# A change to a kernel

A Trainium2 kernel in raw Bass. Each change is traced through the code before it is run; then its result is given, and at the end why.

## The inputs

From the reference program:

~~~python
D_MODEL = 1024
BATCH = 1
SEQ = 256
DEPTH = 2
CONV_WIDTH = D_MODEL // 2
CONV_GROUPS = 8
CONV_KERNEL = 31
N_HEADS = 8
HEAD_DIM = 64
N_KV_HEADS = 2
GQA = N_HEADS // N_KV_HEADS
ATTN_WIDTH = N_HEADS * HEAD_DIM
KV_WIDTH = N_KV_HEADS * HEAD_DIM
MIX_WIDTH = CONV_WIDTH + ATTN_WIDTH
N_BRANCH = 3
IN_WIDTH = 2 * CONV_WIDTH + ATTN_WIDTH + 6 * KV_WIDTH + N_HEADS * N_BRANCH
CMP_BLOCK = 32
CMP_STRIDE = 16
CMP_HIDDEN = 256
SEL_BLOCK = 64
SEL_TOPK = 8
WINDOW = 512
Q_BLOCK = 128
FORCE_BONUS = 1e4
NEG_INF = -1e30
D_FF = 2816
N_EXPERTS = 8
TOP_K = 2
D_FF_EXPERT = 3584
N_DENSE = (DEPTH + 1) // 2
N_MOE = DEPTH // 2
EPS = 1e-6
kernel_name = "hymba_conformer_nsa_moe_block"
_drawn_inputs = setup_inputs
def setup_inputs(seed: int = 0) -> dict:
    key = jax.random.key(seed)
    ks = jax.random.split(key, 32)
    def nrm(k, shape, scale):
        return jax.random.normal(k, shape, jnp.float32) * scale
    L, Dh = DEPTH, HEAD_DIM
    return {
        "x": nrm(ks[0], (BATCH, SEQ, D_MODEL), 1.0),
        "attn_norm_g": 1.0 + nrm(ks[1], (L, D_MODEL), 0.02),
        "w_in": nrm(ks[2], (L, D_MODEL, IN_WIDTH), D_MODEL ** -0.5),
        "conv_dw_w": nrm(ks[3], (L, CONV_KERNEL, CONV_WIDTH), CONV_KERNEL ** -0.5),
        "conv_dw_b": nrm(ks[4], (L, CONV_WIDTH), 0.02),
        "conv_ln_g": 1.0 + nrm(ks[5], (L, CONV_WIDTH), 0.02),
        "conv_ln_b": nrm(ks[6], (L, CONV_WIDTH), 0.02),
        "q_norm_g": 1.0 + nrm(ks[7], (L, Dh), 0.02),
        "k_norm_g": 1.0 + nrm(ks[8], (L, N_BRANCH, Dh), 0.02),
        "cmp_pos_k": nrm(ks[9], (L, CMP_BLOCK, Dh), 0.1),
        "cmp_pos_v": nrm(ks[10], (L, CMP_BLOCK, Dh), 0.1),
        "cmp_k_w1": nrm(ks[11], (L, CMP_BLOCK * Dh, CMP_HIDDEN), (CMP_BLOCK * Dh) ** -0.5),
        "cmp_k_b1": nrm(ks[12], (L, CMP_HIDDEN), 0.02),
        "cmp_k_w2": nrm(ks[13], (L, CMP_HIDDEN, Dh), CMP_HIDDEN ** -0.5),
        "cmp_k_b2": nrm(ks[14], (L, Dh), 0.02),
        "cmp_v_w1": nrm(ks[15], (L, CMP_BLOCK * Dh, CMP_HIDDEN), (CMP_BLOCK * Dh) ** -0.5),
        "cmp_v_b1": nrm(ks[16], (L, CMP_HIDDEN), 0.02),
        "cmp_v_w2": nrm(ks[17], (L, CMP_HIDDEN, Dh), CMP_HIDDEN ** -0.5),
        "cmp_v_b2": nrm(ks[18], (L, Dh), 0.02),
        "w_out": nrm(ks[19], (L, MIX_WIDTH, D_MODEL), MIX_WIDTH ** -0.5),
        "ffn_norm_g": 1.0 + nrm(ks[20], (L, D_MODEL), 0.02),
        "dense_w1": nrm(ks[21], (N_DENSE, D_MODEL, D_FF), D_MODEL ** -0.5),
        "dense_w3": nrm(ks[22], (N_DENSE, D_MODEL, D_FF), D_MODEL ** -0.5),
        "dense_w2": nrm(ks[23], (N_DENSE, D_FF, D_MODEL), D_FF ** -0.5),
        "router_w": nrm(ks[24], (N_MOE, D_MODEL, N_EXPERTS), D_MODEL ** -0.5),
        "moe_w1": nrm(ks[25], (N_MOE, N_EXPERTS, D_MODEL, D_FF_EXPERT), D_MODEL ** -0.5),
        "moe_w3": nrm(ks[26], (N_MOE, N_EXPERTS, D_MODEL, D_FF_EXPERT), D_MODEL ** -0.5),
        "moe_w2": nrm(ks[27], (N_MOE, N_EXPERTS, D_FF_EXPERT, D_MODEL), D_FF_EXPERT ** -0.5),
    }
def setup_inputs(seed=0):
    import zlib
    import numpy as np
    out = dict(_drawn_inputs(seed))
    spreads = {}
    factors = {'q_norm_g': 2.689,
     'k_norm_g': 4.149,
     'cmp_pos_k': 3.113,
     'cmp_k_b1': 8.0,
     'cmp_k_b2': 6.557,
     'cmp_v_b1': 2.822,
     'cmp_v_b2': 3.737}
    for name, (base, spread) in spreads.items():
        noise = np.random.default_rng([zlib.crc32(name.encode()), seed]).standard_normal(out[name].shape)
        drawn = base * np.exp(spread * noise) if base else spread * noise
        out[name] = __import__('jax').numpy.asarray(drawn.astype(out[name].dtype))
    for name, factor in factors.items():
        out[name] = (out[name] * factor).astype(out[name].dtype)
    return out
~~~

## The kernel

This version passes the check below. Parts that the changes do not touch are left out, as marked.

~~~python
from contextlib import ExitStack
import concourse.bass as bass
from concourse import mybir
P = 128
BANK = 512
ALU = mybir.AluOpType
ACT = mybir.ActivationFunctionType
F32 = mybir.dt.float32
F32R = mybir.dt.float32r
I32 = mybir.dt.int32
AX_X = mybir.AxisListType.X
NEG = -1e30
EPS = 1e-6
def hymba_trunk(nc, x, w_in, cmp_k_w1, cmp_v_w1, w_out, dense_w1, dense_w3, dense_w2,
                moe_w1, moe_w3, moe_w2, small, rows, router, out):
    S, D = x.shape
    L = w_in.shape[0]
    CONV = w_out.shape[1] // 2
    HD, KV, G = 64, 2, 4
# ... lines 20 to 24 left out
    MC = CPAD + NCMP
    HID = cmp_k_w1.shape[2]
    FD = dense_w1.shape[1]
# ... lines 28 to 33 stand in the diff
    ZA = w_in.shape[2] - 2 * CONV
    AW = H * HD
    KC0, VC0, KS0, VS0, KW0, VW0, GL0 = [AW + i * KV * HD for i in range(7)]
# ... lines 37 to 39 left out
    assert NT == 2 and NH == 2 and S <= 512 and FE % BANK == 0 and FD % P == 0 and L == 2
    sizes = [("attn_g", KD), ("ffn_g", KD), ("conv_w", CC * TAPS), ("conv_b", CC), ("ln_g", CC), ("ln_b", CC),
# ... lines 42 to 53 left out
    for l in range(L):
# ... lines 55 to 75 left out
    CHUNK = tuple(sum(SUBS[:c]) for c in range(BLOCKS))
# ... lines 77 to 103 left out
        return ((0, 1),) if lanes is SHARED else tuple((n,) for n in range(len(lanes)))
# ... lines 105 to 171 left out
    with ctx:
        def sb(name, shape, dt=F32):
            return ctx.enter_context(nc.sbuf_tensor(name, shape, dt))
        def sem(name):
            return ctx.enter_context(nc.semaphore(name))
# ... lines 177 to 183 left out
        x_sb = sb("x_sb", [P, NT, D])
        hn = sb("hn", [P, NT, D])
# ... lines 186 to 189 left out
        ident = sb("ident", [P, P])
        before = sb("before", [P, P])
        ones = sb("ones", [P, P])
# ... lines 193 to 200 left out
        rms = sb("rms", [P, 2])
# ... lines 202 to 211 left out
        tie = sb("tie", [P, E])
# ... lines 213 to 287 left out
        h_rows = sb_e("h_rows", [P, NT, D])
# ... lines 289 to 295 left out
        key, rank, room, extra = sb_e("key", [P, E]), sb_e("rank", [P, E]), sb_e("room", [P, E]), sb_e("extra", [P, E])
# ... lines 297 to 303 left out
        bank = [ctx.enter_context(nc.psum_tensor(f"bank{b}", [P, BANK], F32)) for b in range(8)]
# ... lines 305 to 311 left out
        ss_ready, ms_ready, rms_ready, hn_ready = sem("ss_ready"), sem("ms_ready"), sem("rms_ready"), sem("hn_ready")
        hT_psum, hT_ready = sem("hT_psum"), sem("hT_ready")
# ... lines 314 to 338 left out
        wo_psum, x_ready = sem("wo_psum"), sem("x_ready")
        w_hi_ready, w_lo_ready, w_used = sem("w_hi_ready"), sem("w_lo_ready"), sem("w_used")
        hTs_hi, hTs_ready = sem("hTs_hi"), sem("hTs_ready")
# ... lines 342 to 349 stand in the diff
        sg_ready, act_ready = sem("sg_ready"), sem("act_ready")
        actT_psum, actT_ready = sem("actT_psum"), sem("actT_ready")
        sel_ready, own_psum, own_ready = sem("sel_ready"), sem("own_psum"), sem("own_ready")
# ... lines 353 to 361 left out
        def source(kind, l, c):
            if kind == "win":
                n = min(BANK, w_in.shape[2] - c * BANK)
                return w_in[l, :, c * BANK:c * BANK + n].rearrange("(k p) n -> p k n", p=P), KD, n
# ... lines 366 to 368 left out
            if kind == "wout":
                return w_out[l, :, c * BANK:(c + 1) * BANK].rearrange("(k p) n -> p k n", p=P), KD, BANK
# ... lines 371 to 437 left out
        def wait_part(eng, j, key):
# ... lines 439 to 459 left out
        ZDUP_BANK, HID_BANK, KC_BANK, CS_BANK = (6, 7), 2, 6, 7
# ... lines 461 to 463 left out
        PT_BANK = ((0, 7), (4, 5), (4, 6), (5, 6), (5, 6), (0, 7))
        WO_BANK = ((4, 3), (2, 5))
        TR_BANK = ((4, 5, 6, 7), (0, 6, 7, 1))
        LN0 = 24
        SIDES = ((0, 1, 2, 3), (4, 5, 6, 7))
        HBACK_BANK, POS_BANK, COUNT0 = (3, 4, 6, 5), 1, 32
        block = ctx.enter_context(nc.Block())
        @block.sync
        def _(sp):
            for i in range(NT):
                sp.dma_start(x_sb[:, i, :], x[i * P:(i + 1) * P, :]).then_inc(x_loaded[i], 16)
            tenant = {}
            for key in stream:
                if key in slot_of:
                    n = slot_of[key]
                    parts, dst, arrived = (2 * (n % SLOTS), 2 * (n % SLOTS) + 1), slot(n), slot_arrived[n % SLOTS]
                else:
                    t = piece_of[key]
                    parts, dst, arrived = (place(t),), raw(t), piece_arrived[t % RAW]
                for before_it in dict.fromkeys(tenant[q] for q in parts if q in tenant):
                    sp.wait_ge(*last_read(before_it))
                tenant.update({q: key for q in parts})
                src, k, m = source(*key)
                dst = dst[:, 0:k * m].rearrange("p (k n) -> p k n", k=k)
                if key in halved:
                    sp.dma_start(dst[:, :, 0:S], src[:, :, 0:S]).then_inc(glu_arrived[0], 16)
                    if key[2] == 1:
                        for c in range(2):
                            sp.dma_start(view("win", key[1], c)[:, :, S:BANK],
                                         source("win", key[1], c)[0][:, :, S:BANK]).then_inc(glu_arrived[1], 16)
                else:
                    sp.dma_start(dst, src).then_inc(arrived, 16)
# ... lines 496 to 498 left out
            def fetch(w, s, lanes, kind, c, at):
                w1, w3, w2 = w
                if kind == "e2" and split_end(lanes, c) and at >= 2 * SUBS[c] - 2:
                    f = CHUNK[c] * FB + 2 * (2 * SUBS[c] - 2)
                    h, k, n = ((0, 0, 4), (1, 0, 2), (1, 2, 2))[at - (2 * SUBS[c] - 2)]
                    src = w2[f * P:(f + 4) * P, h * BANK:(h + 1) * BANK].rearrange("(p k) n -> p k n", k=4)[:, k:k + n, :]
                    dst = part(s)[:, 0:n * BANK].rearrange("p (k n) -> p k n", k=n)
                elif kind == "e2":
                    f = CHUNK[c] * FB + 2 * at
                    src = w2[f * P:(f + 2) * P, :].rearrange("(p k) n -> p k n", k=2)
                    dst = part(s).rearrange("p (k n) -> p k n", k=2)
                else:
                    n = SUBS[c] * BANK
                    src = (w1 if kind == "e1" else w3)[:, at, CHUNK[c] * BANK:CHUNK[c] * BANK + n]
                    dst = part(s)[:, 0:n]
                sp.dma_start(dst, src).then_inc(part_arrived[s], 16)
            for t in range(TURNS):
                w = {}
                for m, (kind, c, half, who) in enumerate(FETCH[t], PARTS[0][t]):
                    s, _, after = PLACE[m]
                    if after is not None:
                        sp.wait_ge(w_used, BASE + after)
                    elif s in tenant:
                        sp.wait_ge(*last_read(tenant[s]))
                    elif s < 2 * SLOTS + 2 * SPLIT:
                        sp.wait_ge(o_psum, NT * L)
# ... lines 525 to 531 stand in the diff
                        else:
                            sp.wait_ge(order_ready, 1)
                            r = RANKS[t][who]
                            w[who] = weights(sp.value_load(order_i[0:1, r:r + 1], min_val=0, max_val=E - 1))
                    fetch(w[who], s, LANES[t], kind, c, half)
            sp.wait_ge(trips_ready, 1)
            more = sp.value_load(trips_i[0:1, 0:1], min_val=0, max_val=1)
            with sp.If(more > 0):
                freed = [last_uses(WHOLE)[key] for key in FETCH_AGAIN]
                sp.wait_ge(w_used, BASE + USES[0][TURNS])
                with sp.Fori(0, E) as j:
                    w = weights(j)
                    for m, (kind, c, half, _) in enumerate(FETCH_AGAIN):
                        if m >= RING_AGAIN:
                            sp.wait_ge(w_used, nth(j, USES, BASE + freed[m - RING_AGAIN]))
                        else:
                            last = m + RING_AGAIN * (FILLED_AGAIN[m] - 1)
                            sp.wait_ge(w_used, nth(j, USES, BASE + freed[last] - USES[1]))
                        fetch(w, m % RING_AGAIN, WHOLE, kind, c, half)
                sp.wait_ge(added, FOUR[0][TURNS] + E * FOUR[1])
            for q in range(NT * NH):
                n, i = divmod(q, NT)
                sp.wait_ge(added, FOUR[0][TURNS - 1] + q + 1)
                sp.dma_start(out[i * P:(i + 1) * P, n * BANK:(n + 1) * BANK],
                             x_sb[:, i, n * BANK:(n + 1) * BANK]).then_inc(stored, 16)
            sp.wait_ge(stored, 16 * NT * NH)
        @block.gpsimd
        def _(pl):
            nc.gpsimd.memset(ident[:], 0.0).then_inc(const_step, 1)
            nc.gpsimd.memset(ones[:], 1.0).then_inc(const_step, 1)
# ... lines 562 to 575 left out
            pl.wait_ge(const_step, 12)
            nc.gpsimd.memset(tie[:, 0:1], float(16 * S * E)).then_inc(tie_ready, 1)
# ... lines 578 to 587 left out
            for n, p0 in enumerate((0, HD)):
                pl.wait_ge(const_ready, 5 + n)
                blk = group_mean[p0:p0 + HD, HD - p0:2 * HD - p0]
                nc.gpsimd.memset(blk, 0.0).then_inc(const_ready, 1)
            pl.wait_ge(const_ready, 7)
# ... lines 593 to 595 left out
            for l in range(L):
                def norm(m):
                    for i in range(NT):
                        pl.wait_ge(ms_ready, NT * m + i + 1)
                        nc.gpsimd.tensor_tensor(rms[:, i:i + 1], ss[:, i:i + 1], minus_half[:, 0:1],
                                                ALU.pow).then_inc(rms_ready, 1)
                def squares(h):
                    pl.wait_ge(centred_ready, 2 * l + h + 1)
                    part = slice(2 * h, 2 * h + 2)
                    nc.gpsimd.tensor_tensor(u[:, part, PAD:], y[:, part, :], y[:, part, :],
                                            ALU.mult).then_inc(squares_ready, 1)
                def deviations(h):
                    pl.wait_ge(var_ready, 2 * l + h + 1)
                    c = slice(LN0 + 8 * h, LN0 + 8 * h + 8)
                    nc.gpsimd.tensor_tensor(rstat[:, c], stat[:, c], minus_half[:, 0:8], ALU.pow).then_inc(rvar_ready, 1)
                def qk_deviations(i):
                    pl.wait_ge(stat_ready, NT * l + i + 1)
                    nc.gpsimd.tensor_tensor(rstat[:, 12 * i:12 * i + 12], stat[:, 12 * i:12 * i + 12],
                                            minus_half[:, 0:12], ALU.pow).then_inc(rstat_ready, 1)
                def compressed_deviations():
                    pl.wait_ge(cstat_ready, l + 1)
                    nc.gpsimd.tensor_tensor(cstat[0:MC, 1:2], cstat[0:MC, 0:1], minus_half[0:MC, 0:1],
                                            ALU.pow).then_inc(rcstat_ready, 1)
                def weighted(n, kv):
                    i, b, h0, nh = units[n]
                    keys = (i + 1) * P
                    pl.wait_ge(scale_ready, kv_count(l, n, kv))
                    p3 = probs[n][:, kv, :].rearrange("p (h k) -> p h k", h=nh)
                    nc.gpsimd.tensor_tensor(p3, p3, pscale[:, n, kv, 0:nh].unsqueeze(2).to_broadcast([P, nh, keys]),
                                            ALU.mult).then_inc(p_ready, 1)
# ... lines 626 to 640 left out
                weighted(4, 1)
                weighted(5, 0)
                weighted(5, 1)
# ... lines 644 to 650 stand in the diff
        @block.scalar
        def _(sc):
            sc.dma_start(par[:], small.rearrange("l p n -> p l n")).then_inc(par_loaded, 16)
# ... lines 654 to 657 left out
            def square_sum(m, i, n):
                if m == 0:
                    sc.wait_ge(x_loaded[i], 16)
                else:
                    sc.wait_ge(x_ready, 4 * (m - 1) + NH * i + n + 1)
                part = slice(n * BANK, (n + 1) * BANK)
                nc.scalar.activation(hn[:, i, part], x_sb[:, i, part], ACT.Square, scale=D ** -0.5,
                                     accum_out=half_ms[:, i, n:n + 1]).then_inc(ss_ready, 1)
            def square_sums(m):
                for i in range(NT):
                    for n in range(NH):
                        square_sum(m, i, n)
            def high_part(t):
# ... lines 671 to 673 left out
                nc.scalar.copy(split_part(0, t), raw(t)).then_inc(w_hi_ready, 1)
            sc.wait_ge(const_ready, 7)
            nc.scalar.copy(ident_r[:], ident[:]).then_inc(mask_ready, 1)
            nc.scalar.copy(causal_r[:], causal[:]).then_inc(mask_ready, 1)
            for l in range(L):
                square_sums(2 * l)
                if l == 0:
# ... lines 681 to 683 left out
                    sc.wait_ge(act_step, L)
                def evacuate_z(c, i):
                    w = min(BANK, ZA - c * BANK)
                    sc.wait_ge(z_psum, 6 * l + Z_COUNT[c][i])
                    nc.scalar.copy(z[:, i, c * BANK:c * BANK + w], bank[Z_BANK[c][i]][:, 0:w]).then_inc(z_ready, 1)
                def z_high(c, part):
# ... lines 690 to 694 left out
                    nc.scalar.copy(z_hi[part], view("win", l, 2 + c)[:, 4 * part:4 * part + 4, :]).then_inc(z_hi_ready, 1)
# ... lines 696 to 701 left out
                def doubled(i):
                    sc.wait_ge(z_ready, 6 * l + Z_COUNT[1][i])
                    src = z[:, i, KC0:KC0 + 4 * HD].rearrange("p (a d) -> p a d", a=4)
                    nc.scalar.copy(zdup[:, i], src.unsqueeze(2).to_broadcast([P, 4, 2, HD])).then_inc(zdup_ready, 1)
# ... lines 706 to 709 left out
                def finished_q(i):
                    sc.wait_ge(qkT_psum, 4 * l + Q_TURN[i])
                    nc.scalar.activation(qT[:, :, i * P:(i + 1) * P], bank[Q_BANK[i]][:].rearrange("p (g t) -> p g t", g=G),
                                         ACT.Copy, scale=q_gain[:, l:l + 1]).then_inc(qkT_ready, 1)
                def finished_k(i):
                    sc.wait_ge(qkT_psum, 4 * l + K_TURN[i])
                    for b in range(2):
                        nc.scalar.activation(kT[:, b, i * P:(i + 1) * P], bank[K_BANK[i]][:, b * P:(b + 1) * P],
                                             ACT.Copy, scale=p_(l, "k_g", 1 + b)).then_inc(qkT_ready, 1)
# ... lines 719 to 734 left out
                def evacuate_cpT(i):
                    sc.wait_ge(cpT_psum, NT * l + i + 1)
                    nc.scalar.copy(cpT[0:2 * CPAD, i, :], bank[CPT_BANK[i]][0:2 * CPAD, :]).then_inc(cpT_ready, 1)
                def evacuate_pT(n, kv):
                    i, b, h0, nh = units[n]
                    sc.wait_ge(pT_psum, kv_count(l, n, kv))
                    src = bank[PT_BANK[n][kv]][:]
                    if i == 0:
                        nc.scalar.copy(probsT_early[:, kv, b, :], src).then_inc(pT_ready, 1)
                    else:
                        nc.scalar.copy(probsT[:, kv, b, :, h0 * P:(h0 + nh) * P],
                                       src.rearrange("p (k n) -> p k n", k=2)).then_inc(pT_ready, 1)
# ... lines 747 to 754 left out
                def attention_high(i, h):
                    sc.wait_ge(hT_ready, 4 * (2 * l) + 2 * i + h + 1)
                    part = (slice(None), slice(4 * h, 4 * h + 4), slice(i * P, (i + 1) * P))
                    nc.scalar.copy(aT_hi[part], hT[part]).then_inc(aT_hi_ready, 1)
# ... lines 759 to 854 left out
                if l == 0:
                    for g in range(NDG + 1):
                        if g >= 1:
# ... lines 858 to 860 left out
                            nc.scalar.copy(dact_hi[:, (g - 1) % 2].rearrange("p a t -> p (a t)"),
# ... lines 862 to 868 left out
                        if g + 1 < NDG:
                            high_part(piece_of["d1", 0, g + 1])
                            high_part(piece_of["d3", 0, g + 1])
# ... lines 872 to 878 stand in the diff
            def gathered(j, lanes, q):
                sc.wait_ge(xs_psum, nth(j, FOUR, q + 1))
                width = len(lanes) * P
                nc.scalar.copy(xs[:, 2 * q:2 * q + 2, 0:width],
# ... lines 883 to 888 left out
            def turned(j, lanes, c, group):
                for sub in range(SUBS[c]):
                    for n in group:
                        sc.wait_ge(actT_psum, nth(j, STEPS, turn_step(lanes, c, n, sub) + 1))
                        nc.scalar.copy(actT[:, n, sub % 2 * BANK:(sub % 2 + 1) * BANK],
                                       bank[turn_bank(j, c, n, sub)][:]).then_inc(actT_ready, 1)
            def own_slots(j, n):
                sc.wait_ge(own_psum, nth(j, OWN, n + 1))
                b = bank[banks(j, ("e2", 0, 0))[n]]
                nc.scalar.copy(selT[:, n, :], b[:, 0:S]).then_inc(own_ready, 1)
                nc.scalar.copy(slot_weight[:, n:n + 1], b[:, S:S + 1]).then_inc(own_ready, 1)
# ... lines 900 to 915 left out
            sc.wait_ge(trips_ready, 1)
# ... lines 917 to 924 left out
        def _(dv):
            steps = [0]
            def link(ins):
                steps[0] += 1
                ins.then_inc(dve_step, 1)
                dv.wait_ge(dve_step, steps[0])
# ... lines 931 to 935 left out
            def mean_square(m, i):
                dv.wait_ge(ss_ready, NH * (NT * m + i + 1))
                V.tensor_scalar(ss[:, i:i + 1], half_ms[:, i, 0:1], half_ms[:, i, 1:2], EPS, ALU.add,
                                ALU.add).then_inc(ms_ready, 1)
            def scaled_rows(m, i):
                dv.wait_ge(rms_ready, NT * m + i + 1)
                V.tensor_scalar(hn[:, i, :], x_sb[:, i, :], rms[:, i:i + 1], None, ALU.mult).then_inc(hn_ready, 1)
            def normalise(m):
                if m > 0:
                    dv.wait_ge(dense_done, 1)
                    for n in range(NH):
                        add_to_x(2 * n, 0, n).then_inc(x_ready, 1)
                mean_square(m, 0)
                if m > 0:
                    dv.wait_ge(w_used, BASE)
                    for n in range(NH):
                        add_to_x(2 * n + 1, 1, n).then_inc(x_ready, 1)
# ... lines 953 to 960 left out
            def gained(m, i, h=None):
                l, ffn = divmod(m, 2)
                gain = p_(l, "ffn_g" if ffn else "attn_g", 0, KD)
                for h in range(2) if h is None else (h,):
                    q = 2 * i + h
                    dv.wait_ge(hT_psum, 4 * m + q + 1)
                    V.tensor_tensor(hT[:, 4 * h:4 * h + 4, i * P:(i + 1) * P],
                                    bank[TR_BANK[m % 2][q]][:].rearrange("p (k t) -> p k t", k=4),
                                    gain[:, 4 * h:4 * h + 4].unsqueeze(2).to_broadcast([P, 4, P]),
                                    ALU.mult).then_inc(hT_ready, 1)
# ... lines 971 to 978 left out
            def eidx_less():
                V.tensor_scalar(eidx[:], eidx[:], -float(E), None, ALU.add).then_inc(eidx_ready, 1)
            for l in range(L):
                if l == 0:
                    normalise(0)
                def glu(c):
                    dv.wait_ge(sig_ready, CC * l + c + 1)
                    V.tensor_tensor(u[:, c, PAD:], bank[GLU_BANK[c]][:, 0:S], sig[:, c % 2, :], ALU.mult).then_inc(u_ready, 1)
                def conv_taps(c0, taps):
                    if taps[0] == 0:
                        dv.wait_ge(u_ready, CC * l + c0 + 2)
                    for tap in taps:
                        for c in (c0, c0 + 1):
                            w = p_(l, "conv_w", c * TAPS + tap)
                            if tap == 0:
                                V.tensor_scalar(y[:, c, :], u[:, c, 0:S], w, p_(l, "conv_b", c), ALU.mult,
                                                ALU.add).then_inc(conv_step, 1)
                            else:
                                dv.wait_ge(conv_step, conv_n[0] - 1)
                                V.scalar_tensor_tensor(out=y[:, c, :], in0=u[:, c, tap:tap + S], scalar=w,
                                                       in1=y[:, c, :], op0=ALU.mult,
                                                       op1=ALU.add).then_inc(conv_step, 1)
# ... lines 1001 to 1015 left out
                def blocks(a):
                    dv.wait_ge(blk_clear, l + 1)
                    dv.wait_ge(zdup_psum, 2 * l + a + 1)
                    for kv in range(KV):
                        for q in range(2):
                            r = slice(q * HD, (q + 1) * HD)
                            src = bank[ZDUP_BANK[a]][r, kv * S:(kv + 1) * S].rearrange("p (c o e) -> p c o e", e=2, o=8)
                            for half in range(2):
                                dst = blkT[r, a, 8 * half:8 * half + 8, kv * CPAD:kv * CPAD + NCMP]
                                V.tensor_tensor(dst, src[:, half:half + NCMP, :, q].rearrange("p c o -> p o c"),
                                                par[r, l, col["pos"] + a * LP + 8 * half:
                                                    col["pos"] + a * LP + 8 * half + 8].unsqueeze(2)
                                                .to_broadcast([HD, 8, NCMP]), ALU.add).then_inc(blk_ready, 1)
                def square_sums_z(i):
# ... lines 1030 to 1032 left out
                    V.tensor_scalar(stat[:, i * 12:(i + 1) * 12], stat[:, i * 12:(i + 1) * 12], 1.0 / HD, EPS,
                                    ALU.mult, ALU.add).then_inc(stat_ready, 1)
# ... lines 1035 to 1071 left out
                def scaled_probs(n, kv):
# ... lines 1073 to 1079 left out
                    V.tensor_tensor(sc_, sc_, gv, ALU.mult).then_inc(scale_ready, 1)
# ... lines 1081 to 1085 left out
                def variances(h):
                    dv.wait_ge(var_psum, 2 * l + h + 1)
                    V.tensor_scalar(stat[:, LN0 + 8 * h:LN0 + 8 * h + 8], bank[VAR_BANK[h]][:, 0:8], EPS, None,
                                    ALU.add).then_inc(var_ready, 1)
                def group_normed(h):
                    dv.wait_ge(rvar_psum, 2 * l + h + 1)
                    part = y[:, 2 * h:2 * h + 2, :]
                    V.tensor_tensor(part, part, bank[DEV_BANK[h]][:].rearrange("p (c t) -> p c t", c=2),
                                    ALU.mult).then_inc(yn_ready, 1)
# ... lines 1095 to 1103 left out
                def compressed_probs():
# ... lines 1105 to 1115 left out
                    V.tensor_tensor(cflat, cflat, crs[:].unsqueeze(2).to_broadcast([P, NT * H, NCMP]),
                                    ALU.mult).then_inc(cp_ready, 1)
                m = 2 * l + 1
                def projected(i, n):
                    dv.wait_ge(wo_psum, 4 * l + NH * i + n + 1)
                    add_to_x(WO_BANK[i][n], i, n).then_inc(x_ready, 1)
# ... lines 1122 to 1232 left out
                group_normed(1)
                if l == 0:
                    low_part(piece_of["d3", 0, 0])
# ... lines 1236 to 1256 stand in the diff
                            dv.wait_ge(dact_hi_ready, g)
                            V.tensor_tensor(dact_lo[:, (g - 1) % 2].rearrange("p a t -> p (a t)"),
                                            dact[:, (g - 1) % 2, :],
# ... lines 1260 to 1265 left out
                        if g < NDG:
                            dv.wait_ge(dsg_ready, g + 1)
                            dv.wait_ge(w_used, piece_of["d3", 0, g] + 1)
                            V.tensor_tensor(dact[:, g % 2, :], dsg[:, g % 2, :], bank[6 + g % 2][:],
                                            ALU.mult).then_inc(dact_ready, 1)
# ... lines 1271 to 1273 left out
            def r_(a):
                return rt[:, a]
            def bc(v):
# ... lines 1277 to 1283 stand in the diff
                link(V.tensor_tensor(r_(tmp), r_(tmp), eidx[:], ALU.mult))
                link(V.tensor_reduce(idx, r_(tmp), AX_X, ALU.min))
                link(V.tensor_tensor(r_(onehot), eidx[:], bc(idx), ALU.is_equal))
            first_max(logits, rv[:, 0, :], 1, 2, rv[:, 4, :])
            link(V.scalar_tensor_tensor(out=r_(3), in0=r_(1), scalar=-3e38, in1=logits, op0=ALU.mult, op1=ALU.add))
            first_max(r_(3), rv[:, 1, :], 4, 2, rv[:, 5, :])
            V.tensor_tensor(r_(5), r_(1), r_(4), ALU.add).then_inc(chosen_ready, 1)
            V.tensor_tensor(rv[:, 2, :], rv[:, 1, :], rv[:, 0, :], ALU.subtract).then_inc(lse_ready, 1)
            dv.wait_ge(chosen_ready, 1)
# ... lines 1293 to 1302 stand in the diff
            link(V.tensor_tensor(perm[:], rank[:].unsqueeze(1).to_broadcast([P, E, E]),
                                 rank_at[:].unsqueeze(2).to_broadcast([P, E, E]), ALU.is_equal))
# ... lines 1305 to 1310 stand in the diff
                link(V.tensor_reduce(dst, moved[:], AX_X, ALU.add))
            in_order(pos_tab[:, :, 0:E], r_(9))
            def chosen_slots(slots, numbers, column):
# ... lines 1314 to 1333 left out
            dv.wait_ge(lexp_ready, 1)
# ... lines 1335 to 1353 left out
            V.tensor_copy(trips_i[:], mcount[:, 0:1]).then_inc(trips_ready, 1)
            dv.wait_ge(trips_ready, 1)
            def gated(j, lanes, c, n):
                dv.wait_ge(w_used, up_done(j, lanes, "e3", c, n))
                for sub in range(SUBS[c]):
                    dv.wait_ge(sg_ready, nth(j, STEPS, step(lanes, c, n, sub) + 1))
                    cols = slice(sub * BANK, (sub + 1) * BANK)
                    V.tensor_tensor(act[n][:, cols], act[n][:, cols], bank[banks(j, ("e3", c, n))[sub]][:],
                                    ALU.mult).then_inc(act_ready, 1)
            def summing(j, lanes, c, n, halves=range(NH)):
                for h in halves:
# ... lines 1365 to 1370 left out
                    if c == 0:
                        V.tensor_scalar(ye[:, n, cols], b[:], slot_weight[:, n:n + 1], None,
                                        ALU.mult).then_inc(summed, 1)
                    else:
                        dv.wait_ge(summed, nth(j, SUMS, sums(lanes, c - 1, n) + h + 1))
                        V.scalar_tensor_tensor(out=ye[:, n, cols], in0=b[:], scalar=slot_weight[:, n:n + 1],
                                               in1=ye[:, n, cols], op0=ALU.mult, op1=ALU.add).then_inc(summed, 1)
# ... lines 1378 to 1408 left out
        def _(pe):
            T = nc.tensor
            pe.wait_ge(const_ready, 7)
            def keep_busy(b, n):
# ... lines 1413 to 1423 stand in the diff
                    if upper and n == KD // 2:
                        pe.wait_ge(*upper)
                    last = T.matmul(dst, lhs(k), rhs(k), start=(n == 0), stop=(n == len(chunks) - 1))
                return last
            for l in range(L):
                if l > 0:
                    keep_busy(4, 12)
                transpose_rows(2 * l, 0)
                if l > 0:
                    pe.wait_ge(x_ready, 4 * (2 * l - 1) + 1)
                    keep_busy(0, 6)
                transpose_rows(2 * l, 1)
                pe.wait_ge(hT_ready, 4 * (2 * l) + 3)
                def z_product(c, i):
# ... lines 1438 to 1441 left out
                    if c == 2:
                        product(dst, lambda k: hT[:, k, r], lambda k: w[:, k, :], range(KD)).then_inc(z_psum, 1)
# ... lines 1444 to 1507 left out
                def transpose_ck():
                    pe.wait_ge(kcn_ready, l + 1)
                    T.transpose(bank[KC_BANK][:, P:P + MC], kcn[0:MC].rearrange("p e d -> p (e d)"),
                                ident[0:MC, 0:MC]).then_inc(kcT_psum, 1)
# ... lines 1512 to 1598 left out
                A_PART, B_PART, O_PART = (0, 1), (2, 3), tuple(range(CC, KD))
                def project(i, n, chunks):
                    w = view("wout", l, n)
                    for k in chunks:
                        last = T.matmul(bank[WO_BANK[i][n]][:], mixT[:, k, i * P:(i + 1) * P], w[:, k, :],
                                        start=(k == 0), stop=(k == B_PART[-1]))
                    if chunks == B_PART:
                        last.then_inc(wo_psum, 1)
# ... lines 1607 to 1702 left out
                project(0, 1, O_PART)
# ... lines 1704 to 1710 left out
                project(1, 1, A_PART)
# ... lines 1712 to 1717 left out
                pe.wait_ge(mix_ready, NT * l + 2)
                project(1, 0, O_PART)
                pe.wait_ge(conv_mix, CC * l + 4)
# ... lines 1721 to 1730 stand in the diff
                                        start=(k == 0), stop=(k == KD - 1))
                    return last
                def token_rows(i):
                    for h in range(2):
                        for k in range(4):
                            last = T.transpose(bank[HBACK_BANK[2 * i + h]][:, k * P:(k + 1) * P],
                                               hT[:, 4 * h + k, i * P:(i + 1) * P], ident[:])
# ... lines 1738 to 1753 stand in the diff
                    pe.wait_ge(hTs_ready, 3)
                    def up(kind, g):
                        t = piece_of[kind, 0, g]
# ... lines 1757 to 1759 left out
                        hi, lo = split_views(t, KD)
                        for f in range(2):
                            dst = bank[(4 if kind == "d1" else 6) + g % 2][:, f * S:(f + 1) * S]
                            c = slice(f * P, (f + 1) * P)
                            for k in range(KD):
                                if k == KD // 2:
# ... lines 1766 to 1768 left out
                                last = T.matmul(dst, lo[:, k, c], hT_hi[:, k, :], start=False, stop=(k == KD - 1))
                        last.then_inc(w_used, 1)
                    def down(g):
# ... lines 1772 to 1775 left out
                        order = [(f, n, i) for f in range(2) for n in range(NH) for i in range(NT)]
                        if g == NDG - 1:
                            order.sort(key=lambda o: o[2])
                        for f, n, i in order:
# ... lines 1780 to 1785 left out
                            if end and (n, i) == (NH - 1, 0):
                                last.then_inc(dense_done, 1)
                        last.then_inc(w_used, 1)
                    for g in range(NDG):
                        up("d1", g)
                        up("d3", g)
# ... lines 1792 to 1802 stand in the diff
                width = len(lanes) * P
                for k in range(2):
                    kk = 2 * q + k
                    for i in range(NT):
                        last = T.matmul(bank[gather_banks(j)[(q + 2) % 4]][:, k * S:k * S + width], h_rows[:, i, kk * P:(kk + 1) * P],
# ... lines 1808 to 1900 left out
            def own_slots(j, lanes, n, columns, scattering):
                b = banks(j, ("e2", 0, 0))[n]
                pe.wait_ge(trips_ready, 1)
# ... lines 1904 to 1925 left out
            def turn(j, lanes, columns, previous=None, following=None):
                scattering = previous is not None
                for c in range(BLOCKS):
# ... lines 1929 to 1942 left out
                    for group in together(lanes):
                        for sub in range(SUBS[c]):
                            for n in group:
                                transposes(j, lanes, c, n, sub, following is not None)
# ... lines 1947 to 1953 stand in the diff
                gather(0, LANES[0], q)
            for t in range(TURNS):
                turn(t, LANES[t], RANKS[t], LANES[t - 1] if t > 0 else None, LANES[t + 1] if t + 1 < TURNS else None)
            scatter(TURNS - 1, LANES[TURNS - 1], (1,))
            pe.wait_ge(trips_ready, 1)
# ... lines 1959 to 1967 left out
def kernel(**inputs):
# ... lines 1969 to 1973 left out
    B, S, D = a["x"].shape
    L, P = a["w_in"].shape[0], 128
    HD, KV, G = 64, 2, 4
# ... lines 1977 to 2011 left out
~~~

## The check

Each version is built for the chip and then run in the instruction-level simulator with its race detector on. The run must end, and the outputs must be finite and agree with the reference within bounds. A version can fail by a data race, a semaphore race, a deadlock, NaN or inf, wrong values, a read of memory that it has not written, or a refusal by the build. The simulator fills memory that was never written with NaN and refuses most reads of bytes that still belong to an earlier tile. The race detector takes semaphore waits and drains, with what follows from them, as order. Queue order serves between TensorE's matmuls and transposes, except in the row-tile case below; on another engine it does not order a compute instruction's write after an earlier compute instruction's read, whatever the distance. It also counts as data races, when nothing orders them, two engines on one PSUM bank and 32-partition quadrant, reads included; two matmuls from different row tiles of one tiling mode into one bank and quadrant; and two Pool instructions in which different Q7 cores both read or both write the same 16 partitions, the cores being counted from each operand's start partition. A wait on an engine's compute instruction covers its earlier compute instructions. Most reads of SBUF or PSUM bytes last written under another tensor's name are refused, padding included.

## Change 1, to the kernel above

~~~diff
--- before.py
+++ after.py
@@ -28,6 +28,7 @@
     E, FE = moe_w1.shape[0], moe_w1.shape[2]
     NT = S // P
     KD = D // P
+    FILL = (5, 24)
     NH = D // BANK
     CC = CONV // P
     LP = CMP_BLOCK * HD // P
@@ -342,8 +343,8 @@
         dsg_ready, dact_ready, dact_hi_ready, dact_lo_ready = (
             sem("dsg_ready"), sem("dact_ready"), sem("dact_hi_ready"), sem("dact_lo_ready"))
         dve_step, act_step = sem("dve_step"), sem("act_step")
-        logit_psum, lse_ready, lexp_ready, chosen_ready, pos_psum, trips_ready, eidx_ready, tie_ready = (
-            sem("logit_psum"), sem("lse_ready"), sem("lexp_ready"), sem("chosen_ready"), sem("pos_psum"),
+        logit_psum, lse_ready, lexp_ready, chosen_ready, count_psum, pos_psum, trips_ready, eidx_ready, tie_ready = (
+            sem("logit_psum"), sem("lse_ready"), sem("lexp_ready"), sem("chosen_ready"), sem("count_psum"), sem("pos_psum"),
             sem("trips_ready"), sem("eidx_ready"), sem("tie_ready"))
         order_ready, iota_ready = sem("order_ready"), sem("iota_ready")
         hback_psum, h_ready = sem("hback_psum"), sem("h_ready")
@@ -525,7 +526,7 @@
                     elif s < RING + ONCE - 1:
                         sp.wait_ge(*last_read(("wout", L - 1, NH - 1)))
                     else:
-                        sp.wait_ge(hT_psum, 8 * L)
+                        sp.wait_ge(ss_ready, 2 * L * NT * NH)
                     if who not in w:
                         if RANKS[t][who] == 0:
                             w[who] = weights(0)
@@ -644,7 +645,7 @@
                 squares(1)
                 deviations(1)
                 norm(2 * l + 1)
-            pl.wait_ge(hn_ready, NT * (2 * L - 1) + 1)
+            pl.wait_ge(x_ready, 4 * (2 * L - 1))
             for at, base, n in ((0, HALF, QUARTER), (QUARTER, 0, HALF)):
                 nc.gpsimd.iota(iota_x[:, at:at + n], pattern=[[1, n]], base=base, channel_multiplier=0,
                                allow_small_or_imprecise_dtypes=True).then_inc(iota_ready, 1)
@@ -872,7 +873,9 @@
             for q in range(4):
                 i, h = divmod(q, 2)
                 sc.wait_ge(hback_psum, q + 1)
-                nc.scalar.copy(h_rows[:, i, h * BANK:(h + 1) * BANK], bank[HBACK_BANK[q]][:]).then_inc(h_ready, 1)
+                sc.wait_ge(rms_ready, NT * (2 * L - 1) + i + 1)
+                nc.scalar.activation(h_rows[:, i, h * BANK:(h + 1) * BANK], bank[HBACK_BANK[q]][:], ACT.Copy,
+                                     scale=rms[:, i:i + 1]).then_inc(h_ready, 1)
             sc.wait_ge(lse_ready, 1)
             nc.scalar.activation(rv[:, 3, :], rv[:, 2, :], ACT.Exp).then_inc(lexp_ready, 1)
             nc.scalar.activation(cstat[:, 1:2], ones[:, 0:1], ACT.Silu)
@@ -1236,21 +1239,25 @@
                 projected(0, 0)
                 projected(0, 1)
                 mean_square(m, 0)
-                scaled_rows(m, 0)
-                projected(1, 0)
-                gained(m, 0, 0)
-                projected(1, 1)
-                gained(m, 0, 1)
-                mean_square(m, 1)
                 if l == 0:
+                    scaled_rows(m, 0)
+                    projected(1, 0)
+                    gained(m, 0, 0)
+                    projected(1, 1)
+                    gained(m, 0, 1)
+                    mean_square(m, 1)
                     split_low(0, 0)
-                scaled_rows(m, 1)
-                if l == 0:
+                    scaled_rows(m, 1)
                     split_low(0, 1)
-                gained(m, 1)
-                if l == 0:
+                    gained(m, 1)
                     split_low(1, 0)
                     split_low(1, 1)
+                else:
+                    gained(m, 0)
+                    projected(1, 0)
+                    projected(1, 1)
+                    gained(m, 1)
+                    mean_square(m, 1)
                 if l == 0:
                     for g in range(NDG + 1):
                         if g >= 1:
@@ -1277,7 +1284,9 @@
                 return v.unsqueeze(2).to_broadcast([P, NT, E])
             dv.wait_ge(eidx_ready, 1)
             dv.wait_ge(logit_psum, 1)
-            logits = bank[0][:, 0:NT * E].rearrange("p (i e) -> p i e", i=NT)
+            dv.wait_ge(rms_ready, NT * 2 * L)
+            logits = r_(10)
+            link(V.tensor_tensor(logits, bank[0][:, 0:NT * E].rearrange("p (i e) -> p i e", i=NT), bc(rms[:]), ALU.mult))
             def first_max(src, top, onehot, tmp, idx):
                 link(V.tensor_reduce(top, src, AX_X, ALU.max))
                 link(V.tensor_tensor(r_(tmp), src, bc(top), ALU.is_equal))
@@ -1293,10 +1302,9 @@
             link(V.tensor_scalar(r_(8), r_(5), float(4 * S), -float(4 * S), ALU.mult, ALU.add))
             dv.wait_ge(tie_ready, 1)
             dv.wait_ge(iota_ready, 2)
-            dv.wait_ge(pos_psum, 1)
+            dv.wait_ge(count_psum, 1)
             link(V.scalar_tensor_tensor(out=key[:], in0=bank[POS_BANK][:, COUNT0:COUNT0 + E], scalar=float(E), in1=tie[:],
                                         op0=ALU.mult, op1=ALU.add))
-            V.tensor_tensor(r_(9), r_(8), bank[POS_BANK][:, 0:NT * E].rearrange("p (i e) -> p i e", i=NT), ALU.add)
             link(V.tensor_tensor(above[:], key[:].unsqueeze(1).to_broadcast([P, E, E]),
                                  key[:].unsqueeze(2).to_broadcast([P, E, E]), ALU.is_gt))
             link(V.tensor_reduce(rank[:], above[:], AX_X, ALU.add))
@@ -1305,6 +1313,8 @@
             link(V.tensor_tensor(above[:], perm[:], rank_at[:].unsqueeze(1).to_broadcast([P, E, E]), ALU.mult))
             link(V.tensor_reduce(order_f[:], above[:], AX_X, ALU.add))
             V.tensor_copy(order_i[:], order_f[:]).then_inc(order_ready, 1)
+            dv.wait_ge(pos_psum, 1)
+            link(V.tensor_tensor(r_(9), r_(8), bank[POS_BANK][:, 0:NT * E].rearrange("p (i e) -> p i e", i=NT), ALU.add))
             def in_order(dst, src):
                 for i in range(NT):
                     link(V.tensor_tensor(moved[:, i], perm[:], src[:, i].unsqueeze(1).to_broadcast([P, E, E]), ALU.mult))
@@ -1413,11 +1423,16 @@
                 for _ in range(n):
                     T.transpose(bank[b][:, 0:P], ident[:], ident[:])
             def transpose_rows(m, i, h=None):
-                pe.wait_ge(hn_ready, NT * m + i + 1)
+                last_norm = m == 2 * L - 1
+                if not last_norm:
+                    pe.wait_ge(hn_ready, NT * m + i + 1)
+                src = x_sb if last_norm else hn
                 for h in range(2) if h is None else (h,):
+                    if last_norm:
+                        pe.wait_ge(x_ready, 4 * (m - 1) + NH * i + h + 1)
                     for k in range(4):
                         last = T.transpose(bank[TR_BANK[m % 2][2 * i + h]][:, k * P:(k + 1) * P],
-                                           hn[:, i, (4 * h + k) * P:(4 * h + k + 1) * P], ident[:])
+                                           src[:, i, (4 * h + k) * P:(4 * h + k + 1) * P], ident[:])
                     last.then_inc(hT_psum, 1)
             def product(dst, lhs, rhs, chunks, upper=None):
                 for n, k in enumerate(chunks):
@@ -1721,10 +1736,15 @@
                 project(0, 0, B_PART)
                 project(0, 1, B_PART)
                 project(1, 1, O_PART)
-                project(1, 0, B_PART)
-                transpose_rows(2 * l + 1, 0, 0)
-                project(1, 1, B_PART)
-                transpose_rows(2 * l + 1, 0, 1)
+                if l == 0:
+                    project(1, 0, B_PART)
+                    transpose_rows(2 * l + 1, 0, 0)
+                    project(1, 1, B_PART)
+                    transpose_rows(2 * l + 1, 0, 1)
+                else:
+                    transpose_rows(2 * l + 1, 0)
+                    project(1, 0, B_PART)
+                    project(1, 1, B_PART)
                 def route(i, chunks):
                     for k in chunks:
                         last = T.matmul(bank[0][:, i * E:(i + 1) * E], hT[:, k, i * P:(i + 1) * P], router_sb[:, k, :],
@@ -1738,16 +1758,18 @@
                         last.then_inc(hback_psum, 1)
                 if l == 0:
                     keep_busy(3, 24)
+                    transpose_rows(2 * l + 1, 1)
                 else:
+                    transpose_rows(2 * l + 1, 1, 0)
                     pe.wait_ge(hT_ready, 4 * (2 * l + 1) + 2)
-                    route(0, range(KD))
-                transpose_rows(2 * l + 1, 1)
-                if l == 1:
-                    token_rows(0)
+                    route(0, range(4))
+                    transpose_rows(2 * l + 1, 1, 1)
+                    route(0, range(4, KD))
                     pe.wait_ge(hT_ready, 4 * (2 * l + 1) + 3)
                     route(1, range(4))
                     pe.wait_ge(hT_ready, 4 * (2 * l + 2))
                     route(1, range(4, KD)).then_inc(logit_psum, 1)
+                    token_rows(0)
                     token_rows(1)
                 if l == 0:
                     keep_busy(3, 20)
@@ -1792,11 +1814,12 @@
                         if g >= 1:
                             down(g - 1)
                     down(NDG - 1)
-            keep_busy(2, 5)
+            keep_busy(2, FILL[0])
             pe.wait_ge(chosen_ready, 1)
             chosen = rt[:, 5]
             T.matmul(bank[POS_BANK][:, COUNT0:COUNT0 + E], ones[:], chosen[:, 0, :], start=True, stop=False)
-            T.matmul(bank[POS_BANK][:, COUNT0:COUNT0 + E], ones[:], chosen[:, 1, :], start=False, stop=True)
+            T.matmul(bank[POS_BANK][:, COUNT0:COUNT0 + E], ones[:], chosen[:, 1, :], start=False, stop=True) \
+                .then_inc(count_psum, 1)
             T.matmul(bank[POS_BANK][:, 0:NT * E], before[:], chosen.rearrange("p i e -> p (i e)"), start=True, stop=False)
             T.matmul(bank[POS_BANK][:, E:2 * E], ones[:], chosen[:, 0, :], start=False, stop=True).then_inc(pos_psum, 1)
             def gather(j, lanes, q):
@@ -1947,7 +1970,7 @@
                             if sub > 0:
                                 down(j, lanes, c, group, sub - 1, following is not None)
                         down(j, lanes, c, group, SUBS[c] - 1, following is not None)
-            keep_busy(2, 3)
+            keep_busy(2, FILL[1])
             pe.wait_ge(sel_ready, SELECTS[0][1])
             pe.wait_ge(h_ready, 4)
             for q in range(4):
~~~

### Trace

1. The hunks, in order.
- `FILL = (5, 24)`: constants for two `keep_busy` calls on bank 2.
- New semaphore `count_psum`.
- SP: the last-resort wait `hT_psum >= 8*L` becomes `ss_ready >= 2*L*NT*NH` = 16.
- Pool: the `iota_x` wait becomes `x_ready >= 12`.
- ScalarE: the `h_rows` evacuation scales by `rms[:, i:i+1]` after `rms_ready >= 7 + i`.
- VectorE, l = 1: `scaled_rows` is dropped, and `gained`, `projected`, `mean_square` are reordered.
- VectorE: logits are scaled by `rms` into `r_(10)`.
- VectorE: `key` waits on `count_psum`; the `r_(9)` add moves behind `pos_psum`.
- TensorE: `transpose_rows` for m = 3 reads `x_sb`, waiting on `x_ready`.
- TensorE, l = 1: `transpose_rows(3, 0)` comes before `project(1, *, B_PART)`.
- TensorE, l = 1: `route`, `transpose_rows(3, 1, h)` and `token_rows` are reordered (banks 0, 6, 7, 1, 3, 4, 5).
- `count_psum` is incremented on the second count matmul (bank 1).
- The last `keep_busy` grows from 3 to 24.

2. Can every wait for m = 3 be met? `x_ready` stands at 8 after m = 1 and m = 2. The four `projected` calls raise it to 9, 10, 11, 12, and TensorE waits `8 + 2i + h + 1`, the same numbers.
- TensorE: `project(0, n, B_PART)` gives `wo_psum` 5, 6. The transposes of tile 0 wait for `x_ready` 9, 10 and give `hT_psum` 13, 14. `project(1, n, B_PART)` gives 7, 8.
- VectorE: `mean_square(3, 0)` waits `ss_ready >= 14`, which needs only `x_ready` 10. `gained(3, 0)` waits 13, 14, `projected(1, n)` waits 7, 8, `gained(3, 1)` waits 15, 16.
- `mean_square(3, 1)` waits 16, then Pool raises `rms_ready` to 8, the value VectorE and ScalarE wait for.
No printed wait reaches 7 on `hn_ready`, which now ends at 6. The chain has no cycle.

3. Banks of the new transposes. `TR_BANK[1]` = (0, 6, 7, 1), and `WO_BANK` holds 4, 3, 2, 5, so the early transposes into 0 and 6 do not touch the open groups of tile 1 in banks 2 and 5. Earlier readers of 0 and 6 include ScalarE's `evacuate_pT` and VectorE. TensorE has waited for `x_ready` 9, which covers VectorE's earlier instructions, and for `mix_ready`. The attention readers of these banks sit in lines left out. `route(0)` writes bank 0 after `hT_ready >= 14`, which follows `gained`'s reads of banks 0 and 6.

4. The split of `route(0)`. `route(0, range(4))` opens a group in bank 0, the transposes between go to bank `TR_BANK[1][3]` = 1, and `route(0, range(4, KD))` finishes it. The Trainium skill, PSUM — Partial Sum Buffer, says a first matmul clears written-bits only in its own bank, so bank 0's bits survive. `route(1)` starts only after tile 0's group is complete; it clears bits, not data, and columns 0..7 keep their sums.

5. `token_rows` writes banks 3, 4, 6, 5 after `hT_ready >= 16`. That increment comes from `gained(3, 1)`, behind all four `projected` reads (4, 3, 2, 5) and the read of bank 6. ScalarE's copies wait on `hback_psum`. `keep_busy(2, ...)` follows on the same queue, after VectorE left bank 2. Those banks are in order.

6. Values. `hT` now holds transposed `x` times gain, without the per-token factor. Logits have tokens on partitions, and `bc(rms[:])` broadcasts [P, 2] to [P, NT, E], so each token gets its factor. `h_rows` has tokens on partitions too, scaled by column i. The instruction has one PSUM input, and a [128, 1] scale pointer is legal on ScalarE. `rms[:, i]` is written for the last time at m = 3, and both readers wait on it. `r_(10)` needs `rt` to have at least 11 planes; its declaration is left out.

7. The SP and Pool waits. `ss_ready` 16 is ScalarE's last Square output into `hn`, and with `scaled_rows` gone for m = 3 it is the last printed access to `hn` by name. It also follows `x_ready` 12. Pool's `x_ready >= 12` is already implied by `norm(3)`, which waits `ms_ready >= 8`. What shares bytes with `iota_x` and with the ring parts is left out.

8. Bank 1 after `chosen_ready`. TensorE issues four matmuls back to back:
- M1, M2: `bank[POS_BANK][:, COUNT0:COUNT0 + E]`, columns 32..39, with `.then_inc(count_psum, 1)` on M2.
- M3: `bank[POS_BANK][:, 0:NT * E]`, columns 0..15.
- M4: `bank[POS_BANK][:, E:2 * E]`, columns 8..15, with `.then_inc(pos_psum, 1)`.
VectorE now runs `dv.wait_ge(count_psum, 1)` and then reads `bank[POS_BANK][:, COUNT0:COUNT0 + E]` for `key`. Is that read ordered against M3 and M4?
- Before it, VectorE waits for `tie_ready`, `iota_ready` and `count_psum`. The first two come from Pool, and the third covers only M1 and M2. The `pos_psum` wait that covered M4 has moved below `order_ready`.
- After it, TensorE has no wait between M2 and M3, so the writes do not wait for the read either.
All accesses span 128 partitions, so all four quadrants of bank 1 are shared. The Trainium skill, PSUM — Partial Sum Buffer, states that two engines on one bank and quadrant collide even at disjoint columns, and the check counts that pairing as a data race. The `key` read and M3, M4 are unordered in both directions.

9. Remaining places. The moved `r_(9)` add waits `pos_psum`, so it follows M4, and `link` orders it before `in_order(pos_tab[:, :, 0:E], r_(9))`. `count_psum` has a single increment and a single wait, so no second increment can meet it. M3's `start=True` clears bits in bank 1 but leaves the counts, so the stored data stays right. `keep_busy(2, 24)` only lengthens a run of writes to bank 2.

10. Weighing. Steps 2 to 7 close on printed lines, apart from the attention readers of banks 0 and 6, the size of `rt` and the aliased buffers, which are left out and show no fault in what is printed. Step 8 does not close: the missing order holds on every schedule, since no wait joins VectorE's read of bank 1 to TensorE's last two writes there. The forecast is a PSUM bank conflict on bank 1, reported as a data race at the `key` computation.

Verdict before the run: it fails with a data race (chance of passing: 4 in 100).

### Result

The version failed with a data race.

~~~text
PsumBankConflict: PSUM bank conflict (core 0): DVE READ(bank1) and the earlier PE WRITE(bank1) both use PSUM bank 1, partitions 0-31, and nothing orders them: the earlier instruction is PE instruction #2457 and engine DVE is only synchronized with PE instructions through #2455.
Prior Instruction I-7442 :  PE Matmult out=[dt.float32@bank1_set+8:[[512, 128], [1, 8]]] in=[dt.float32@rt_set+80:[[256, 128], [1, 8]], dt.float32@ones_set:[[128, 128], [1, 128]]] start_tensor_calc=False stop_tensor_calc=True tile_size=(128, 128) tile_position=(0, 0)  update:S[pos_psum]++1
Current Instruction I-4219 : DVE TensorScalarPtr wait:S[count_psum]>=1 out=[dt.float32@key_set:[[8, 128], [1, 8]]] in=[dt.float32@bank1_set+32:[[512, 128], [1, 8]], 8, dt.float32@tie_set:[[8, 128], [1, 8]]] op0=AluOpType.mult reverse0=False op1=AluOpType.add reverse1=False apply_transpose=False is_tensor_scalar_addr=False is_scalar_tensor_tensor=True is_tensor_tensor_scan=False negate_second_output=False  update:S[dve_step]++1
~~~

## Trying a fix

Step 8 found this: TensorE #2457, which updates `pos_psum`, is M4. The wait on `count_psum` covers TensorE only through #2455, M2. The DVE read at `bank1_set+32` is the `key` computation. Moving the positions to bank 0 keeps both early starts.

~~~diff
--- before.py
+++ after.py
@@ -1315,5 +1315,5 @@
             V.tensor_copy(order_i[:], order_f[:]).then_inc(order_ready, 1)
             dv.wait_ge(pos_psum, 1)
-            link(V.tensor_tensor(r_(9), r_(8), bank[POS_BANK][:, 0:NT * E].rearrange("p (i e) -> p i e", i=NT), ALU.add))
+            link(V.tensor_tensor(r_(9), r_(8), bank[0][:, 0:NT * E].rearrange("p (i e) -> p i e", i=NT), ALU.add))
             def in_order(dst, src):
                 for i in range(NT):
@@ -1821,6 +1821,6 @@
             T.matmul(bank[POS_BANK][:, COUNT0:COUNT0 + E], ones[:], chosen[:, 1, :], start=False, stop=True) \
                 .then_inc(count_psum, 1)
-            T.matmul(bank[POS_BANK][:, 0:NT * E], before[:], chosen.rearrange("p i e -> p (i e)"), start=True, stop=False)
-            T.matmul(bank[POS_BANK][:, E:2 * E], ones[:], chosen[:, 0, :], start=False, stop=True).then_inc(pos_psum, 1)
+            T.matmul(bank[0][:, 0:NT * E], before[:], chosen.rearrange("p i e -> p (i e)"), start=True, stop=False)
+            T.matmul(bank[0][:, E:2 * E], ones[:], chosen[:, 0, :], start=False, stop=True).then_inc(pos_psum, 1)
             def gather(j, lanes, q):
                 width = len(lanes) * P
~~~

M3 and M4 leave bank 1. VectorE's linked `logits` product, its printed read of bank 0, ends before `chosen_ready`, so bank 0 is free, and `r_(9)` reads it after `pos_psum`. M3 still opens the group that M4 finishes. The gathers wait for `sel_ready`, likely raised after `r_(9)`. The risks are a left-out reader of positions in bank 1 and a second fault in left-out lines. Both look small. Chance of passing: 88 in 100.

The patched version passed the check.

The run confirms that M3 and M4 in `bank[0]` leave the `key` read of bank 1 ordered, in the simulator and not on a chip. The patch cures the fault and gives up no overlap or part of the change. Bank 0 has another printed VectorE reader besides the `logits` product: `gained(m, 0)`, also before `chosen_ready`. "likely raised after `r_(9)`" guessed at left-out lines. Other choices were to move the counts to a free bank, or to put the `key` read back behind `pos_psum`, which takes back its early start.

## Why change 1 failed

The deciding rule is in the check and in the Trainium skill, PSUM — Partial Sum Buffer: two engines on one bank and quadrant collide even at disjoint columns. Before the change the same read stood behind the `pos_psum` wait, which covered all four matmuls.

A run on a chip would be harmed whenever the accesses overlap in time: that page reports a collision error, and says that colliding readers mostly get wrong data.

The trace in hindsight. Step 8 decided it, and it holds: a wait on the second matmul's increment says nothing of the two that follow it into the same bank.

Step 3 rested on left-out lines for the attention readers of banks 0 and 6, step 6 for the size of `rt`, step 7 for the bytes shared with `iota_x` and the ring parts. The message gives `rt_set` a row of 256 elements, 16 planes of 16, so `r_(10)` fits. The patched version keeps those lines and passed, which settles the other doubts for the simulator only. The trace named no second fault, and none showed.

To carry over. When a PSUM read is moved to an earlier semaphore, list the matmuls that TensorE issues after that increment and check that none writes the same bank and quadrant, whatever the columns, unless a wait puts that write after the read.
